# A change to a kernel

A Trainium2 kernel in raw Bass. Each change is traced through the code before it is run; then its result is given, and at the end why.

## The inputs

From the reference program:

~~~python
D_MODEL = 1024
BATCH = 1
SEQ = 256
DEPTH = 2
MIX_WIDTH = 2 * D_MODEL
RET_WIDTH = MIX_WIDTH // 4
SSD_WIDTH = MIX_WIDTH // 2
FOX_WIDTH = MIX_WIDTH // 4
RET_HEAD_DIM = 128
RET_HEADS = RET_WIDTH // RET_HEAD_DIM
SSD_HEAD_DIM = 64
SSD_HEADS = SSD_WIDTH // SSD_HEAD_DIM
SSD_GROUPS = 2
SSD_STATE = 128
CONV_K = 4
CONV_DIM = SSD_WIDTH + 2 * SSD_GROUPS * SSD_STATE
FOX_HEAD_DIM = 64
FOX_HEADS = FOX_WIDTH // FOX_HEAD_DIM
CHUNK = 128
Q_BLOCK = 128
ROPE_BASE = 10000.0
EPS = 1e-6
IN_SIZES = (RET_WIDTH, RET_WIDTH, RET_WIDTH, RET_WIDTH,
            CONV_DIM, SSD_HEADS, SSD_WIDTH,
            FOX_WIDTH, FOX_WIDTH, FOX_WIDTH, FOX_WIDTH,
            FOX_HEADS)
N_IN = sum(IN_SIZES)
IN_OFFSETS = tuple(int(v) for v in np.cumsum(IN_SIZES)[:-1])
GRID_W = 64
CTX_LEN = 256
CONV_DIM_2 = 512
CONV_K_2 = 31
MLSTM_HEADS = 4
MLSTM_DIM = 1024
MLSTM_HEAD_DIM = MLSTM_DIM // MLSTM_HEADS
MLSTM_CHUNK = 64
M_INIT = -1e30
ATTN_HEADS = 8
ATTN_KV_HEADS = 2
def setup_inputs(seed=0):
    out = dict(first_inputs(seed))
    for name, value in second_inputs(seed + 1).items():
        if name != "x":
            out[name + "_2"] = value
    return out
def setup_inputs(seed=0):
    import zlib
    import numpy as np
    out = dict(_drawn_inputs(seed))
    spreads = {}
    factors = {'norm_g': 5.324,
     'conv_b': 6.723,
     'd_skip': 9.439,
     'ssd_norm_g': 8.0,
     'b_forget': 3.666,
     'norm1_w_2': 7.552,
     'norm2_w_2': 6.51,
     'branch_gate_b_2': 8.0,
     'conv_dw_b_2': 8.0,
     'conv_ln_w_2': 8.0,
     'conv_ln_b_2': 8.0,
     'mlstm_norm_w_2': 8.0,
     'q_norm_w_2': 8.0,
     'k_norm_w_2': 8.0,
     'ffn_conv_b_2': 7.051}
    for name, (base, spread) in spreads.items():
        noise = np.random.default_rng([zlib.crc32(name.encode()), seed]).standard_normal(out[name].shape)
        drawn = base * np.exp(spread * noise) if base else spread * noise
        out[name] = jnp.asarray(drawn.astype(out[name].dtype))
    for name, factor in factors.items():
        out[name] = (out[name] * factor).astype(out[name].dtype)
    return out
~~~

## The kernel

This version passes the check below. Parts that the changes do not touch are left out, as marked.

~~~python
from contextlib import ExitStack
import numpy as np
import concourse.bass as bass
from concourse import mybir
F32 = mybir.dt.float32
F32R = mybir.dt.float32r
I32 = mybir.dt.int32
ALU = mybir.AluOpType
ACT = mybir.ActivationFunctionType
AX_X = mybir.AxisListType.X
P = 128
D = 1024
KT = D // P
SEQ = 256
CTX = 256
DEPTH = 2
# ... lines 17 to 34 left out
TT = CTX + SEQ
DW_K, DW_T = 31, 4
# ... lines 37 to 113 left out
        at = 0
# ... lines 115 to 129 left out
        at, n = SMALL[name]
# ... lines 131 to 197 left out
    def whole(name, a, l, c0, r0=0, nk=KT, n=256):
# ... lines 199 to 226 left out
        for b, (name, nk) in enumerate((("w_conv_out_2", 4), ("w_attn_out_2", 4), ("w_mlstm_out_2", 8))):
# ... lines 228 to 273 left out
    places, prior, ahead_of_kept = [], [], {}
# ... lines 275 to 294 left out
    def step(self, *names):
        self.n += 1
        for name in names:
            self.found[name] = (self.key, self.n)
        return self.sems[self.key], 1
    def wait_ge(self, sem, value):
        if self.seen.get(id(sem), 0) < value:
            self.eng.wait_ge(sem, value)
            self.seen[id(sem)] = value
def program(nc, w, out, known):
# ... lines 305 to 307 left out
    with ctx:
        def sb(name, shape, dt=F32):
            return ctx.enter_context(nc.sbuf_tensor(name, shape, dt))
        ps = ctx.enter_context(nc.psum_tensor("ps", [P, 8, 512], F32))
        xcT = sb("xcT", [P, KT, TT])
        def under(shape, at=0):
            with ExitStack() as inner:
                if at:
                    inner.enter_context(nc.sbuf_tensor(f"ahead_{len(laid)}_{at}", [P, at], F32))
                return inner.enter_context(nc.sbuf_tensor(f"parts_{len(laid)}_{at}", shape, F32R))
# ... lines 318 to 336 left out
        mod1 = sb("mod1", [P, DEPTH, 24])
# ... lines 338 to 380 left out
        arena = sb("arena", [P, N_ARENA])
# ... lines 382 to 397 left out
        def col(group, name):
            at = 0
            for x, n in PARAM_ROWS[group]:
                if x == name:
                    return cols[:, GROUPS.index(group), at:at + n]
                at += n
            raise KeyError(name)
        ident, ones = const("ident"), const("ones")
# ... lines 406 to 439 left out
        A.at = RETP_AT + 4 * SEQ
        rstd = A(5, SEQ // 4)
        X = Carve(xpad_at)
# ... lines 443 to 463 left out
        B = Carve()
        glup_at = B.at
        glup = B(DW_T, 2, SEQ + DW_K - 1)
        B.at += -B.at % LINE
        assert B.at == CACC_AT
        cacc = B(DW_T, TT)
# ... lines 470 to 478 left out
        aq = B(4, TT)
        ak_at = B.at
        ak = B(TT)
        kdup = B(2, TT)
# ... lines 483 to 490 left out
        a_nm, a_sum = B(4), B(4)
# ... lines 492 to 495 left out
        assert M.at <= glup_at + 2 * 2 * (SEQ + DW_K - 1)
        T = Carve(pb_at)
        g_x = T(4, TT, parts=ROWS)
        g_e = T(2, TT, parts=ROWS)
        g_c = T(2, TT, parts=ROWS)
        sqt = Carve(pb_at)(8, 512)
# ... lines 502 to 508 stand in the diff
        sgt = Carve(mv_at)(2, 2, TT)
        mtmp = Carve(mv_at + 2048)(2, TT)
        mv_sq = Carve(glup_at)(4, TT)
        mo_low = Carve(ak_at)(4, TT)
        def m_tok(hd, t):
            return mq[:, 2 * hd + t // 2, t % 2 * M_DH:(t % 2 + 1) * M_DH]
# ... lines 515 to 528 left out
        block = ctx.enter_context(nc.Block())
# ... lines 530 to 564 left out
        def when(name):
            if known is None:
                return sems["pe"], 0
            key, value = known[name]
            return sems[key], value
        @block.sync
        def _(sync):
# ... lines 572 to 578 left out
            def load_slot(n):
# ... lines 580 to 586 left out
                for nk, c0, nn, src, *place in parts:
                    k0, p0, p1 = (place + [0, 0, P][len(place):])[0:3]
                    load(f"ring{place_of[n]}", slot_view(name)[p0:p1, k0:k0 + nk, c0:c0 + nn], src, ("slot", name))
            load("c_row", c_row[:, 0, :], w["c_row"][0:1, :].to_broadcast([P, D]), "c_row")
# ... lines 591 to 598 left out
            load("small", posi, w["positions"][0:1, :].to_broadcast([P, SEQ]), "small")
            first_main = len(ada_first) + 2
            load_slot(first_main)
            for n in range(first_main + 1, len(slots)):
# ... lines 603 to 612 left out
                if slots[n][0] == ("z", 0, 0):
                    for vector in (1, 2):
                        load("c_rows", c_row[:, vector, :], w["c_row"][vector:vector + 1, :].to_broadcast([P, D]), "c_rows")
# ... lines 616 to 619 left out
        @block.tensor
        def _(tensor):
# ... lines 622 to 625 left out
            def unit(name, banks=None):
                banks = banks or rotation[0]
                b = banks[turn_of.get(banks, 0) % len(banks)]
                turn_of[banks] = turn_of.get(banks, 0) + 1
                if bank_owner[b] is not None:
                    pe.wait_ge(*when(("read", bank_owner[b])))
                bank_owner[b] = name
                units[name] = b
                return ps[:, b, :]
# ... lines 635 to 637 left out
            def mm(o, a, b, first=True, last=True):
                return tensor.matmul(o, a, b, start=first, stop=last)
# ... lines 640 to 692 left out
            def first_layer(l):
# ... lines 694 to 805 left out
                def ssd_decay(h):
                    u = unit(("ssdb", l, h), DECAY_BANKS)
                    pe.wait_ge(*when(("row_parts", l)))
                    mm(u[:, 0:CAUSAL], row_pick[0:ROWS, h:h + 1].to_broadcast([ROWS, P]), row_parts).then_inc(*pe.step(("full", ("ssdb", l, h))))
# ... lines 810 to 846 left out
                def fox_turn(h):
# ... lines 848 to 852 left out
                    tensor.transpose(u[:, SEQ:CAUSAL], s[:, SEQ:CAUSAL], ident).then_inc(*pe.step(("full", ("foxt", l, h))))
# ... lines 854 to 935 left out
            def second_layer(l):
# ... lines 937 to 949 left out
                ak_bank, av_bank = (unit((part, l), None if l else (b,)) for part, b in (("ak", 3), ("av", 4)))
                def keys(e, tiles):
# ... lines 952 to 955 left out
                    if e and k == KT - 1:
                        i.then_inc(*pe.step(("full", ("ak", l))))
# ... lines 958 to 1021 left out
                for g in range(4):
                    u = unit(("mg", l, g))
                    pe.wait_ge(*when(("g_raw", l)))
                    for at in range(0, ROWS, 32):
                        i = mm(u[at:at + 32, :], ident[0:16, g * 4:g * 4 + 32], g_raw)
                    i.then_inc(*pe.step(("full", ("mg", l, g))))
                project("mk", 4, 0, 1)
                project("aq", 2, lo)
                def qk_blocks(t):
                    return range(lo // P if t else 0, 4)
                def qk_sums(tiles):
                    u = unit(("qksum", l)) if tiles[0] == 0 else ps[:, units[("qksum", l)], :]
                    for t in tiles:
                        pe.wait_ge(*when(("aqsq", l, t - 1) if t else ("aksq", l)))
                        for b in qk_blocks(t):
                            at = (4 * t + b) * 2
                            i = mm(u[:, at:at + 2], qk_sq(t)[:, b * P:(b + 1) * P], const("blk"))
                    if tiles[-1] == 4:
# ... lines 1040 to 1059 stand in the diff
                project_strip("mq", 1, lo, ahead_of_lows=lambda: qk_sums((4,)))
                project_slot("mq", 1, lo)
                qk_spread()
                project_slot("mq", 2, lo)
                qk_turn()
                project_slot("mq", 3, lo)
                u = unit(("mcol", l))
                pe.wait_ge(*when(("g_row", l, 0)))
                pe.wait_ge(*when(("g_row", l, 1)))
                for d in range(2):
                    for b in range(4):
                        at = (d * 4 + b) * 4
                        tensor.transpose(u[:, at:at + 4], g_c[0:4, d, b * P:(b + 1) * P], ident[0:4, 0:4])
                        i = tensor.transpose(u[:, 32 + at:36 + at], g_x[0:4, 2 * d + 1, b * P:(b + 1) * P], ident[0:4, 0:4])
                i.then_inc(*pe.step(("full", ("mcol", l))))
                streams = [(CTX, TT)] if lo else [(0, CTX), (CTX, TT)]
                jobs = [(h, c0, nk) for c0, nk in streams for h in range(A_HEADS)]
                def att_scores(n):
# ... lines 1078 to 1084 stand in the diff
                    for b in range(2):
                        for e in range(2):
                            part = slice(e * 64, (e + 1) * 64)
                            u = ps[:, units[("atts", l, n + e, b)], 0:nk]
                            mm(u, aq[part, h // 2, c0 + b * P:c0 + (b + 1) * P], ak[part, 0:nk]).then_inc(*pe.step(("full", ("atts", l, n + e, b))))
                def att_turn(n):
                    h, c0, nk = jobs[n]
                    for b in range(2):
                        u = unit(("attt", l, n, b), TURN_BANKS)
                        pe.wait_ge(*when(("attp", l, n, b)))
                        for kb in range(nk // P):
                            i = tensor.transpose(u[:, kb * P:(kb + 1) * P], att_p[:, n % 2, b, kb * P:(kb + 1) * P], ident)
                        i.then_inc(*pe.step(("full", ("attt", l, n, b))))
                def att_values(n):
                    h, c0, nk = jobs[n]
                    unit(("atto", l, h // 2, c0), ATTO_BANKS)
# ... lines 1101 to 1104 left out
                    for kb in range(nk // P):
                        for e in range(2):
                            u = ps[e * 64:(e + 1) * 64, units[("atto", l, h // 2, c0)], 0:SEQ]
                            i = mm(u, av[:, kb, e * 64:(e + 1) * 64], att_pT[:, (n + e) % 4, kb, :], kb == 0, kb == nk // P - 1)
                    i.then_inc(*pe.step(("attv", l, n // 2), ("full", ("atto", l, h // 2, c0))))
# ... lines 1110 to 1147 left out
                def m_rows(hd, d):
                    u = unit(("ma", l, hd, d))
                    sel = row_pick[0:ROWS, hd:hd + 1].to_broadcast([ROWS, P])
# ... lines 1151 to 1161 left out
                def m_turn(t):
# ... lines 1163 to 1165 left out
                    for b in range(lo // P, 4):
                        i = tensor.transpose(u[:, b * P:(b + 1) * P], m_tok(hd, b)[:, k * P:(k + 1) * P], ident)
# ... lines 1168 to 1189 left out
                for t in range(DW_T):
                    pe.wait_ge(*when(("cacc", l, t)))
                    i = mm(u[:, lo:TT], ones.to_broadcast([P, P]), cacc[:, t, lo:TT], t == 0, t == DW_T - 1)
# ... lines 1193 to 1201 left out
                for t in range(DW_T):
                    pe.wait_ge(*when(("lnsq", l, t)))
                    i = mm(u[:, lo:TT], ones.to_broadcast([P, P]), mv_sq[:, t, lo:TT], t == 0, t == DW_T - 1)
# ... lines 1205 to 1308 left out
        def bank(name):
            return ps[:, units[name], :]
        def full(name):
            return ("full", name)
        def read(name):
            return ("read", name)
        @block.scalar
        def _(scalar):
# ... lines 1317 to 1333 left out
            def first_layer(l):
# ... lines 1335 to 1373 left out
                if l == 0:
                    scalar.activation(nega[:, :], nega[:, :], ACT.Exp).then_inc(*a.step("expa"))
                for s in range(2):
                    high_parts(one, half_no[("xbc", l, 0), s])
                    a.wait_ge(*when(full(("fv", l, s))))
                    scalar.activation(fv[:, :, s * 256:(s + 1) * 256], bank(("fv", l, s)).rearrange("p (a b) -> p a b", a=2), ACT.Copy).then_inc(*a.step(("fv", l, s), read(("fv", l, s))))
                def convolved(*tiles):
                    for t in tiles:
                        a.wait_ge(*when(("conv", l, t)))
                        scalar.activation(xconv[:, t, :], xconv[:, t, :], ACT.Silu, bias=col(g1, "conv_b")[:, t:t + 1]).then_inc(*a.step(("xconv", l, t)))
                a.wait_ge(*when("zeros"))
                for s in range(6):
# ... lines 1386 to 1391 left out
                    scalar.activation(xpad[:, 2 * s:2 * s + 2, CONV_K - 1:], bank(("xbc", l, s)).rearrange("p (a b) -> p a b", a=2), ACT.Copy).then_inc(*a.step(("xpad", l, s), read(("xbc", l, s))))
                    convolved(*CONVOLVED.get(("xbc", s), ()))
                for part, dst, scale in (("rq", q1, 1.0), ("rk", k1, RET_DH ** -0.5)):
                    for s in range(2):
# ... lines 1396 to 1400 left out
                        scalar.activation(dst[:, 2 * s:2 * s + 2, :].rearrange("p a b -> p (a b)"), bank((part, l, s)), ACT.Copy, scale=scale).then_inc(*a.step(("raw" + part[1], l, s), read((part, l, s))))
                        convolved(*CONVOLVED.get((part, s), ()))
                for s in range(2):
                    high_parts(one, half_no[("fq", l, s), 1] + 2)
                    a.wait_ge(*when(full(("fq", l, s))))
                    scalar.activation(fqT[:, 2 * s:2 * s + 2, :], bank(("fq", l, s)).rearrange("p (a b) -> p a b", a=2), ACT.Copy, scale=FOX_DH ** -0.5).then_inc(*a.step(("fq", l, s), read(("fq", l, s))))
                convolved(*CONVOLVED["fq", 1])
                for s in range(2):
                    high_parts(one, half_no[("fk", l, s), 1] + 2)
                    a.wait_ge(*when(full(("fk", l, s))))
                    scalar.activation(fkT[:, 2 * s:2 * s + 2, :], bank(("fk", l, s)).rearrange("p (a b) -> p a b", a=2), ACT.Copy).then_inc(*a.step(("fk", l, s), read(("fk", l, s))))
                for b in range(2):
                    for half in range(2):
                        a.wait_ge(*when(full(("xst", l, b, half))))
                        a.wait_ge(*when(("roped", l, "k", 1)))
                        scalar.activation(xs_tok[:, b, half * 512:(half + 1) * 512], bank(("xst", l, b, half)), ACT.Copy).then_inc(*a.step(("xst", l, b, half), read(("xst", l, b, half))))
                for i2 in range(2):
                    a.wait_ge(*when(("reto", l, i2)))
                    scalar.activation(k1[:, 2 * i2:2 * i2 + 2, :], q1[:, 2 * i2:2 * i2 + 2, :], ACT.Square).then_inc(*a.step(("retsq", l, i2)))
# ... lines 1420 to 1425 left out
                def ssd_exp(h):
                    a.wait_ge(*when(("ssdd", l, h)))
                    scalar.activation(ssd_e[:, h % 4, :], ssd_e[:, h % 4, :], ACT.Exp).then_inc(*a.step(("ssde", l, h)))
                def u_done(t):
                    a.wait_ge(*when(("u", l, t)))
                    a.wait_ge(*when(("retv", l, RET_HEADS - 1)))
                    scalar.activation(mixed_high(t), mixed[:, t, :], ACT.Copy, scale=col(g1, "ssd_norm_g")[:, t:t + 1]).then_inc(*a.step(("h_high", "wo1", l, t)))
                    scalar.activation(xconv[:, t, :], mixed[:, t, :], ACT.Square).then_inc(*a.step(("usq", l, t)))
# ... lines 1434 to 1444 left out
                def fox_exps(h):
# ... lines 1446 to 1448 left out
                    scalar.activation(s[:, 0:P], s[:, 0:P], ACT.Exp, scale=-1.0, bias=fox_nm[:, hb, 0:1], accum_out=fox_sum[:, hb, 0:1]).then_inc(*a.step())
                    scalar.activation(s[:, P:CAUSAL], s[:, P:CAUSAL], ACT.Exp, scale=-1.0, bias=fox_nm[:, hb, 1:2], accum_out=fox_sum[:, hb, 1:2]).then_inc(*a.step(("foxe", l, h)))
# ... lines 1451 to 1461 left out
                scalar.activation(last_gate, bank(("fg", l, 1)), ACT.Copy).then_inc(*a.step(("fg_raw", l), read(("fg", l, 1))))
                def mixed_highs(*tiles):
                    for t in tiles:
                        a.wait_ge(*when(("mixed", l, t)))
                        scalar.activation(mixed_high(t), mixed[:, t, :], ACT.Copy).then_inc(*a.step(("h_high", "wo1", l, t)))
                for h in range(FOX_HEADS):
# ... lines 1468 to 1472 left out
                    scalar.activation(fox_pT[:, h % 2, :], bank(("foxt", l, h))[:, 0:CAUSAL], ACT.Copy).then_inc(*a.step(("foxpT", l, h), read(("foxt", l, h))))
                    high_parts(mixing, half_no[("wo", 1, l, 0, 0), 0] + h + 2)
                    if h == 3:
                        a.wait_ge(*when(full(("ssdr", l))))
                        scalar.activation(rms1, bank(("ssdr", l))[:, 0:SEQ], ACT.Copy).then_inc(*a.step(("ssdr", l), read(("ssdr", l))))
                    if h == 1:
# ... lines 1479 to 1481 left out
                        scalar.activation(ret, u[:, 0:SEQ], ACT.Sqrt, scale=1.0 / RET_DH, bias=eps).then_inc(*a.step())
                        scalar.activation(ssd, u[:, SEQ:SEQ + SEQ // 4], ACT.Sqrt, scale=1.0 / D, bias=eps).then_inc(*a.step(("rstd_root", l), read(("stats", l))))
# ... lines 1484 to 1500 left out
            def modulate(l, i2, e, tiles):
                c0, st = ((0, 1), (CTX, 0))[e]
                a.wait_ge(*when(("gain2", l, i2)))
                for t in tiles:
                    a.wait_ge(*when(("xn2", l, i2, t, e)))
                    x = normed(l, i2)[:, t, c0:c0 + SEQ]
                    scalar.activation(x, x, ACT.Identity, scale=gain2[:, l, i2, t, st:st + 1], bias=mod2[:, l, i2 * 24 + t, st:st + 1]).then_inc(*a.step(("h2", l, i2, t) if e else ("h2", l, i2, t, 0)))
            def result_squares(tiles):
                for t in tiles:
                    a.wait_ge(*when(("x1", DEPTH - 1, t)))
                    scalar.activation(xconv[:, t, :], xT[:, t, :], ACT.Square).then_inc(*a.step(("sqf", t)))
                    scalar.activation(x_gained[:, t, :], xT[:, t, :], ACT.Square, scale=col("p0", "final_g")[:, t:t + 1]).then_inc(*a.step(("sqg", t)))
# ... lines 1513 to 1515 left out
            for t in range(KT):
                scalar.activation(ctx_sq[:, t, :], xcT[:, t, 0:CTX], ACT.Square).then_inc(*a.step(("sqc", t)))
# ... lines 1518 to 1525 left out
            scalar.activation(rms1[:, 0:64], rms1[:, 0:64], ACT.Sqrt, scale=1.0 / D, bias=const("eps_eps")).then_inc(*a.step("rootg"))
            rms_root("ssqf", rms1[:, 128:192], D, "rootf", 0, 64)
            def second_layer(l):
                lo = 0 if l < DEPTH - 1 else CTX
                streams = [(CTX, 0)] if lo else [(CTX, 0), (0, 1)]
                g2 = f"p2a_{l}"
                def square(i2, t, c0, c1, added, name):
                    a.wait_ge(*when(added))
                    scalar.activation(normed(l, i2)[:, t, c0:c1], xcT[:, t, c0:c1], ACT.Square).then_inc(*a.step(name))
                def half_root(i2, e):
                    rows = slice(64 * e, 64 * e + 64)
                    a.wait_ge(*when(full(("ssq2", l, i2, e))))
                    scalar.activation(rr[rows, 0, 0:P], bank(("ssq2", l, i2))[rows, 0:P], ACT.Sqrt, scale=1.0 / D, bias=eps[rows, :]).then_inc(*a.step(("root2", l, i2, e), *([read(("ssq2", l, i2))] if e else [])))
# ... lines 1539 to 1553 left out
                def norm(i2, lo, streams):
# ... lines 1555 to 1567 left out
                    for t in range(KT):
                        a.wait_ge(*when(("xn2", l, i2, t)))
                        for n, (c0, st) in enumerate(streams):
                            scalar.activation(normed(l, i2)[:, t, c0:c0 + 256], normed(l, i2)[:, t, c0:c0 + 256], ACT.Identity, scale=gain2[:, l, i2, t, st:st + 1], bias=mod2[:, l, i2 * 24 + t, st:st + 1]).then_inc(*a.step(("h2", l, i2, t)))
                    high_parts(*((("mix", l), half_no[("cug", l, 0), 1]) if i2 == 0 else (("up", l), half_no[("upg", l, 0), 1])))
                norm(0, 0, [(CTX, 0), (0, 1)])
                a.wait_ge(*when(full(("ak", l))))
                scalar.activation(ak, bank(("ak", l)), ACT.Copy).then_inc(*a.step(("akraw", l), read(("ak", l))))
                a.wait_ge(*when(full(("av", l))))
                scalar.activation(av.rearrange("p a b -> p (a b)"), bank(("av", l)), ACT.Copy).then_inc(*a.step(("av", l), read(("av", l))))
                mix = ("mix", l)
                for s in range(2):
                    for j in range(2):
# ... lines 1581 to 1583 left out
                        if t >= 2:
                            a.wait_ge(*when(("glu", l, t - 2)))
# ... lines 1586 to 1590 left out
                scalar.activation(g_raw, bank(("mgraw", l))[0:16, :], ACT.Copy).then_inc(*a.step(("g_raw", l), read(("mgraw", l))))
                def keys(t):
                    high_parts(mix, half_no[("mk", l, t // 2), t % 2] + 2)
                    a.wait_ge(*when(full(("mk", l, t))))
                    scalar.activation(mk[:, t, :], bank(("mk", l, t)), ACT.Copy, scale=M_DH ** -0.5).then_inc(*a.step(("mk", l, t), read(("mk", l, t))))
                keys(0)
                keys(1)
                for g in range(4):
                    a.wait_ge(*when(full(("mg", l, g))))
                    scalar.activation(g_x[:, g, :], bank(("mg", l, g))[0:ROWS, :], ACT.Identity, bias=mgb[:, l, g:g + 1]).then_inc(*a.step(("g_x", l, g), read(("mg", l, g))))
                a.wait_ge(*when(("g_x", l, 3)))
                for d in range(2):
                    scalar.activation(g_e[:, d, :], g_x[:, 2 * d + 1, :], ACT.Abs).then_inc(*a.step(("g_abs", l)))
                a.wait_ge(*when(("g_abs", l)))
                for d in range(2):
                    scalar.activation(g_e[:, d, :], g_e[:, d, :], ACT.Exp, scale=-1.0).then_inc(*a.step(("g_exp", l)))
                a.wait_ge(*when(("g_exp", l)))
                for d in range(2):
# ... lines 1609 to 1623 stand in the diff
                    scalar.activation(mq[:, t, lo:TT], bank(("mq", l, t))[:, lo:TT], ACT.Copy).then_inc(*a.step(("mq", l, t), read(("mq", l, t))))
                    if t == 1:
                        a.wait_ge(*when(full(("qksum", l))))
                        u = bank(("qksum", l))[:, 0:40].rearrange("p (a b c) -> p a b c", a=5, b=4)
                        scalar.activation(qk_r[:, 0], u[:, 0], ACT.Sqrt, scale=1.0 / A_DH, bias=eps).then_inc(*a.step())
                        scalar.activation(qk_r[:, 1:5, lo // P:4], u[:, 1:5, lo // P:4], ACT.Sqrt, scale=1.0, bias=const("eps64")).then_inc(*a.step(("qk_root", l), read(("qksum", l))))
                    if t >= 4:
                        for name in ahead_of_kept[l]:
                            a.wait_ge(*when(("used", name)))
                        for k in range(2 * t - 8, 2 * t - 6):
                            a.wait_ge(*when(("h_high", "mix", l, k)))
                            scalar.activation(h_keep[:, k, :], high_parts_of("mix", l)[:, k, :].bitcast(F32), ACT.Copy).then_inc(*a.step(("h_high", "back", l, k)))
                high_parts(("back", l), half_no[("mv", l, 1), 0])
                def values(quarter):
                    s, b2, b = quarter // 4, quarter // 2 % 2, quarter % 2
                    if b:
                        a.wait_ge(*when(full(("mv", l, s, b2))))
                        scalar.activation(mv[:, 2 * b2:2 * b2 + 2, s, 0:M_DH], bank(("mv", l, s, b2)).rearrange("p (a b) -> p a b", a=2), ACT.Copy).then_inc(*a.step(("mv", l, s, b2), read(("mv", l, s, b2))))
# ... lines 1642 to 1644 left out
                jobs = [(h, c0, nk) for c0, nk in att for h in range(A_HEADS)]
                a.wait_ge(*when(("a_row", l, 0)))
                a.wait_ge(*when(("a_row", l, 1)))
                a.wait_ge(*when(("mcol", l)))
                a.wait_ge(*when(("aqrope", l, 1)))
                a.wait_ge(*when(("akrope", l)))
                def exps(n):
                    h, c0, nk = jobs[n]
                    for b in range(2):
# ... lines 1654 to 1660 stand in the diff
                        a.wait_ge(*when(full(("attt", l, n, b))))
                        if n >= 4:
                            a.wait_ge(*when(("attv", l, n // 2 - 2)))
                        scalar.activation(att_pT[:, n % 4, 0:nk // P, b * P:(b + 1) * P], bank(("attt", l, n, b))[:, 0:nk].rearrange("p (a b) -> p a b", b=P), ACT.Copy).then_inc(*a.step(("attpT", l, n, b), read(("attt", l, n, b))))
                def score_highs(hd, tiles=range(2)):
                    if hd:
                        a.wait_ge(*when(full(("ms", l, hd - 1, 3))))
                    for k in tiles:
# ... lines 1669 to 1671 left out
                        scalar.activation(mk_high[:, k, :], mk[:, t, :], ACT.Copy).then_inc(*a.step())
                        scalar.activation(mq_high[hd][:, k, lo:TT], mq[:, t, lo:TT], ACT.Copy).then_inc(*a.step(("ms_high", l, t)))
# ... lines 1674 to 1689 left out
                scalar.activation(m_cols[:, 2:4], m_cols[:, 2:4], ACT.Exp, scale=-1.0).then_inc(*a.step(("em", l)))
                def squares(hd):
# ... lines 1692 to 1694 left out
                    for t in range(lo // P, 4):
                        x = (em, rr[:, 1, :])[t // 2][:, t % 2 * M_DH:(t % 2 + 1) * M_DH]
                        scalar.activation(x, m_tok(hd, t), ACT.Square, accum_out=m_sq[:, t, hd:hd + 1]).then_inc(*a.step(("mhsq", l, hd)))
                for hd in range(M_HEADS):
                    for d in range(2):
                        for s in range(4):
                            a0, a1 = m_range(d, s, lo)
                            a.wait_ge(*when(("md", l, hd, d, s)))
                            scalar.activation(pbuf[:, d, s, a0:a1], pbuf[:, d, s, a0:a1], ACT.Exp, scale=-1.0).then_inc(*a.step(("me", l, hd, d, s)))
# ... lines 1704 to 1716 left out
                scalar.activation(m_sq[:, lo // P:4], m_sq[:, lo // P:4], ACT.Sqrt, scale=1.0 / M_DH, bias=eps).then_inc(*a.step(("mhroot", l)))
                a.wait_ge(*when(("mhr", l)))
                for hd in range(M_HEADS):
                    for t in range(lo // P, 4):
                        scalar.activation(m_tok(hd, t), m_tok(hd, t), ACT.Copy, scale=m_sq[:, t, hd:hd + 1]).then_inc(*a.step(("mhs", l, hd)))
                    if hd == 1:
                        high_parts(("back", l), half_no[("bg", l, 0, 1), 1])
                for t in range(DW_T):
                    a.wait_ge(*when(("mhs", l, M_HEADS - 1)))
                    a.wait_ge(*when(("lnc", l, t)))
                    scalar.activation(mv_sq[:, t, lo:TT], cacc[:, t, lo:TT], ACT.Square).then_inc(*a.step(("lnsq", l, t)))
                def branch_gate(n):
# ... lines 1729 to 1734 left out
                    scalar.activation(sgt[:, n // 2 % 2, n % 2, lo:TT], bank(("bg", l, b, t))[:, lo:TT], ACT.Sigmoid, bias=col(g2, "branch_gate_b_2")[:, gate * KT + t:gate * KT + t + 1]).then_inc(*a.step(("bgs", l, b, t), read(("bg", l, b, t))))
# ... lines 1736 to 1738 left out
                for t in range(DW_T):
                    a.wait_ge(*when(("lnn", l, t)))
                    scalar.activation(cacc[:, t, lo:TT], cacc[:, t, lo:TT], ACT.Silu, scale=col(g2, "conv_ln_w_2")[:, t:t + 1], bias=col(g2, "conv_ln_b_2")[:, t:t + 1]).then_inc(*a.step(("ln", l, t)))
# ... lines 1742 to 1755 left out
                def down_highs(tiles, *free):
                    for ready in free:
                        a.wait_ge(*when(ready))
                    for t in tiles:
                        a.wait_ge(*when(("act", l, t)))
                        scalar.activation(down_high[l][t][:, lo:TT], act[:, t, lo:TT], ACT.Copy).then_inc(*a.step(("h_high", "down", l, t)))
                for s in range(11):
                    for part, name in enumerate(("upa", "upg")):
                        for j in range(2):
# ... lines 1765 to 1776 left out
                            scalar.activation(o, bank((name, l, t))[:, lo:TT].rearrange("p (a b) -> p a b", b=SEQ), ACT.Copy).then_inc(*a.step(("upad", l, s, part, j), read((name, l, t))))
                            if first_tap_on_scalar(part, lo):
# ... lines 1779 to 1782 left out
                                w0, bias = col(f"p2c_{l}", "ffn_conv_w_2:0")[:, at:at + 1], col(f"p2d_{l}", "ffn_conv_b_2")[:, at:at + 1]
                                o = upc[:, s % 2, part, j, lo:TT].rearrange("p (a b) -> p a b", b=SEQ)
                                scalar.activation(o, upad[:, s % 2, part, j, views[0][0]:2, 0:SEQ], ACT.Identity, scale=w0, bias=bias).then_inc(*a.step(("uc0", l, part, t)))
# ... lines 1786 to 1800 left out
        @block.gpsimd
# ... lines 1802 to 1819 left out
        def _(vector):
# ... lines 1821 to 1843 left out
            def ada_tile(slot, j):
                _, blk, l, s = slot
                t, place = 2 * s + j, slot_view(slot)[:, j, :]
                bias = col(f"p1_{l}", "b_ada") if blk == 1 else col(f"p2a_{l}", "ada_b_2")
# ... lines 1848 to 1850 left out
                for stream in streams:
# ... lines 1852 to 1858 left out
                    vector.tensor_tensor_reduce(out=place if last else ada_dot[:, :], in0=place, in1=c_row[:, stream, :], scale=1.0, scalar=bias[:, t:t + 1], op0=ALU.mult, op1=ALU.add, accum_out=o).then_inc(*v.step(*([("mod", blk, l, t), ("used", slot)] if last else [dotted[-1]])))
# ... lines 1860 to 2171 left out
            def half_norm(l, i2, add):
# ... lines 2173 to 2176 left out
                def scale(e, tiles):
# ... lines 2178 to 2188 left out
                scale(0, range(4, KT))
                root(1)
                scale(1, range(KT))
# ... lines 2192 to 2206 left out
            def second_layer(l):
# ... lines 2208 to 2210 left out
                g2 = f"p2a_{l}"
# ... lines 2212 to 2226 left out
                def first_norm():
                    v.wait_ge(*when(full(("nb", 0, 0))))
                    v.wait_ge(*when(("sqg", KT - 1)))
                    final_g = col("p0", "final_g")
# ... lines 2231 to 2262 left out
                def glu(t):
                    v.wait_ge(*when(("sigg", l, t)))
                    v.wait_ge(*when(full(("cua", l, t))))
                    vector.tensor_tensor(glup[:, t, first:2, side:side + SEQ], bank(("cua", l, t))[:, lo:TT].rearrange("p (a b) -> p a b", b=SEQ), (em, dn)[t % 2][:, lo:TT].rearrange("p (a b) -> p a b", b=SEQ), ALU.mult).then_inc(*v.step(("glu", l, t), read(("cua", l, t))))
                taps_done = [0]
                def taps(n):
                    for m in range(taps_done[0], min(taps_done[0] + n, DW_T * DW_K)):
                        t, k = m // DW_K, m % DW_K
                        o = cacc[:, t, lo:TT].rearrange("p (a b) -> p a b", b=SEQ)
                        wk = col(f"p2b_{l}", "conv_dw_w_2")[:, k * DW_T + t:k * DW_T + t + 1]
                        x = glup[:, t, first:2, k:k + SEQ]
                        if k == 0:
                            v.wait_ge(*when(("glu", l, t)))
                            vector.tensor_scalar(o, x, wk, col(g2, "conv_dw_b_2")[:, t:t + 1], ALU.mult, ALU.add).then_inc(*v.step(("dw", l, t, k)))
# ... lines 2277 to 2280 left out
                def gate_sums(*directions):
                    for d in directions:
# ... lines 2283 to 2286 left out
                        def scan(o, x, op0, op1, start, name):
                            for n, r in enumerate(runs):
                                length = TT if d == 0 else SEQ
                                data0 = one_col[0:ROWS].to_broadcast([ROWS, length]) if op0 == ALU.mult else x[:, r]
# ... lines 2291 to 2320 left out
                glu(0)
                low_part(mix_half + 4)
                glu(1)
# ... lines 2324 to 2327 left out
                glu(2)
                taps(4)
                low_part(mix_half + 8)
                glu(3)
# ... lines 2332 to 2337 left out
                for n in range(16, 27):
                    low_part(mix_half + n)
                    if n < 18:
                        gate_sums(n - 16)
                    if n == 23:
                        gate_rows()
                    if n == 24:
                        v.wait_ge(*when(("qk_root", l)))
# ... lines 2346 to 2357 stand in the diff
                axc, axs = const("axc"), const("axs")
                v.wait_ge(*when(full(("rk2", l))))
                rk = rotq[:, 0, :]
                vector.tensor_tensor(rk, bank(("rk2", l))[:, 0:SEQ], axs, ALU.mult).then_inc(*v.step(("rk_s", l), read(("rk2", l))))
                vector.tensor_tensor(ak[:, CTX:TT], ak[:, CTX:TT], axc, ALU.mult).then_inc(*v.step(("rk_c", l)))
                v.wait_ge(*when(("rk_c", l)))
                vector.tensor_tensor(ak[:, CTX:TT], ak[:, CTX:TT], rk, ALU.add).then_inc(*v.step(("akrope", l)))
                for i2 in range(2):
                    two = lambda x: x.rearrange("p (a b) -> p a b", a=1).to_broadcast([P, 2, SEQ])
                    x = aq[:, 2 * i2:2 * i2 + 2, CTX:TT]
# ... lines 2368 to 2376 left out
                vector.tensor_copy(m_cols, bank(("mcol", l))[:, 0:64].rearrange("p (a b c) -> p a b c", a=4, b=4)).then_inc(*v.step(("mcol", l), read(("mcol", l))))
                att = [(CTX, TT)] if lo else [(0, CTX), (CTX, TT)]
                jobs = [(h, c0, nk) for c0, nk in att for h in range(A_HEADS)]
                def att_max(n):
                    h, c0, nk = jobs[n]
                    for b in range(2):
                        at = 2 * (n % 2) + b
# ... lines 2384 to 2390 stand in the diff
                        at = 2 * (n % 2) + b
                        v.wait_ge(*when(("atte", l, n, b)))
                        vector.reciprocal(a_sum[:, at:at + 1], a_sum[:, at:at + 1]).then_inc(*v.step(("attr", l, n, b)))
                        v.wait_ge(*when(("attr", l, n, b)))
                        vector.tensor_scalar(att_p[:, n % 2, b, 0:nk], att_p[:, n % 2, b, 0:nk], a_sum[:, at:at + 1], None, ALU.mult, ALU.bypass).then_inc(*v.step(("attp", l, n, b)))
                def att_out(n):
                    h, c0, nk = jobs[n]
                    v.wait_ge(*when(full(("atto", l, h // 2, c0))))
                    vector.tensor_copy(aq[:, h // 2, c0:c0 + SEQ], bank(("atto", l, h // 2, c0))[:, 0:SEQ]).then_inc(*v.step(("att", l, h // 2, c0), read(("atto", l, h // 2, c0))))
# ... lines 2400 to 2494 left out
                for t in range(DW_T):
                    vector.tensor_tensor(cacc[:, t, lo:TT], cacc[:, t, lo:TT], dn[:, lo:TT], ALU.subtract).then_inc(*v.step(("lnc", l, t)))
                for t in range(KT):
                    v.wait_ge(*when(full(("mht", l, 2 * (t // 2) + 1))))
                    v.wait_ge(*when(("mo", l, t)))
                    vector.scalar_tensor_tensor(out=mq[:, t, lo:TT], in0=bank(("mht", l, t))[:, lo:TT], scalar=col(g2, "mlstm_norm_w_2")[:, t:t + 1], in1=mo_gate(t)[:, lo:TT], op0=ALU.mult, op1=ALU.mult).then_inc(*v.step(("mh", l, t), read(("mht", l, t))))
# ... lines 2501 to 2503 left out
                v.wait_ge(*when(("lnsq", l, DW_T - 1)))
                for t in range(DW_T):
                    vector.tensor_tensor(cacc[:, t, lo:TT], cacc[:, t, lo:TT], rr[:, 0, lo:TT], ALU.mult).then_inc(*v.step(("lnn", l, t)))
                v.wait_ge(*when(("mh", l, KT - 1)))
                v.wait_ge(*when(("lnsq", l, DW_T - 1)))
                v.wait_ge(*when(full(("lnq", l))))
                def branch_parts(part, x, t0, high, low):
                    v.wait_ge(*when(("lnn", l, DW_T - 1)))
                    for k in range(4):
                        t = t0 + k
                        for ready in [("att", l, t, c0) for c0, _ in streams] if part == "att" else [("mh", l, t)]:
# ... lines 2515 to 2518 left out
                for t in range(DW_T):
# ... lines 2520 to 2528 left out
                for b in range(3):
                    for t in range(KT):
# ... lines 2531 to 2537 left out
                        if n == 2:
                            branch_parts("att", aq, 0, att_highs[l], att_low)
# ... lines 2540 to 2569 left out
                for t in range(KT):
# ... lines 2571 to 2575 left out
                    for n, (c0, st) in enumerate(streams):
                        x = xcT[:, t, c0:c0 + SEQ]
                        vector.scalar_tensor_tensor(out=x, in0=bank(("wo2", l, t))[:, c0:c0 + SEQ], scalar=mod2[:, l, 16 + t, st:st + 1], in1=x, op0=ALU.mult, op1=ALU.add).then_inc(*v.step(("x2", l, 0, t), read(("wo2", l, t))))
# ... lines 2579 to 2591 left out
                for s in range(11):
                    for part, name in enumerate(("a", "g")):
                        for j in range(2):
# ... lines 2595 to 2606 left out
                            bias = col(f"p2d_{l}", "ffn_conv_b_2")[:, at:at + 1]
                            if not first_tap_on_scalar(part, lo):
                                vector.tensor_scalar(o, x[:, :, 0:SEQ], w0, bias, ALU.mult, ALU.add).then_inc(*v.step(("uc0", l, part, t)))
# ... lines 2610 to 2648 left out
    at = lambda n: min(16, n * 16 // jobs + 1) if n else 0
# ... lines 2650 to 2689 left out
~~~

## The check

Each version is built for the chip and then run in the instruction-level simulator with its race detector on. The run must end, and the outputs must be finite and agree with the reference within bounds. A version can fail by a data race, a semaphore race, a deadlock, NaN or inf, wrong values, a read of memory that it has not written, or a refusal by the build. The simulator fills memory that was never written with NaN and refuses most reads of bytes that still belong to an earlier tile.

## Change 1, to the kernel above

~~~diff
--- before.py
+++ after.py
@@ -502,7 +502,7 @@
         att_p = Carve(pb_at)(2, 2, 512)
         att_pT = Carve(pb_at + 2048)(4, 4, SEQ)
         rotq = Carve(EM_AT)(4, SEQ)
-        qk_r = kdup[:, 1, 0:40].rearrange("p (a b c) -> p a b c", a=5, b=4)
+        qk_r = mod1.rearrange("p l t -> p (l t)")[:, 0:40].rearrange("p (a b c) -> p a b c", a=5, b=4)
         def qk_sq(t):
             return (kdup[:, 0, :], em, dn, rr[:, 0, :], rr[:, 1, :])[t]
         merged = mk
@@ -1040,20 +1040,18 @@
                         i.then_inc(*pe.step(("full", ("qksum", l))))
                 def qk_spread():
                     pe.wait_ge(*when(("qk_r", l)))
-                    for t in range(5):
-                        u = unit(("qkb", l, t))
-                        for b in qk_blocks(t):
-                            for e in range(2):
-                                i = mm(u[e * 64:(e + 1) * 64, b * P:(b + 1) * P], qk_r[:, t, b, e:e + 1].to_broadcast([P, 64]), ident)
-                        i.then_inc(*pe.step(("full", ("qkb", l, t))))
+                    u = unit(("qkb", l))
+                    for b in range(4):
+                        for e in range(2):
+                            i = mm(u[e * 64:(e + 1) * 64, b * P:(b + 1) * P], qk_r[:, 0, b, e:e + 1].to_broadcast([P, 64]), ident)
+                    i.then_inc(*pe.step(("full", ("qkb", l))))
                 def qk_turn():
                     u = unit(("rk2", l))
                     pe.wait_ge(*when(("aknorm", l)))
                     mm(u[:, 0:SEQ], const("rotb"), ak[:, CTX:TT]).then_inc(*pe.step(("full", ("rk2", l))))
                     for i2 in range(2):
                         u = unit(("rq2", l, i2))
-                        pe.wait_ge(*when(("aqnorm", l, 2 * i2)))
-                        pe.wait_ge(*when(("aqnorm", l, 2 * i2 + 1)))
+                        pe.wait_ge(*when(("aqraw", l, 2 * i2 + 1)))
                         mm(u, const("rotb"), aq[:, 2 * i2:2 * i2 + 2, CTX:TT]).then_inc(*pe.step(("full", ("rq2", l, i2))))
                 project_strip("mq", 0, lo, ahead_of_last=lambda: qk_sums((0, 1)))
                 qk_sums((2, 3))
@@ -1078,7 +1076,7 @@
                     h, c0, nk = jobs[n]
                     pe.wait_ge(*when(("akrope", l)))
                     pe.wait_ge(*when(("aqrope", l, h // 4)))
-                    pe.wait_ge(*when(("aqnorm", l, h // 2)))
+                    pe.wait_ge(*when(("aqraw", l, h // 2)))
                     for b in range(2):
                         for e in range(2):
                             unit(("atts", l, n + e, b), SCORE_BANKS)
@@ -1609,15 +1607,13 @@
                     scalar.activation(g_e[:, d, :], g_e[:, d, :], ACT.Ln, bias=1.0).then_inc(*a.step(("g_log", l, d)))
                 for t in range(2, KT):
                     keys(t)
+                a.wait_ge(*when(("glu", l, DW_T - 1)))
+                scalar.activation(qk_sq(0), ak, ACT.Square).then_inc(*a.step(("aksq", l)))
                 for t in range(4):
                     high_parts(mix, half_no[("aq", l, t // 2), t % 2] + 2)
                     a.wait_ge(*when(full(("aq", l, t))))
-                    scalar.activation(aq[:, t, lo:TT], bank(("aq", l, t))[:, lo:TT], ACT.Copy).then_inc(*a.step(("aqraw", l, t), read(("aq", l, t))))
-                a.wait_ge(*when(("aqraw", l, 3)))
-                a.wait_ge(*when(("glu", l, DW_T - 1)))
-                scalar.activation(qk_sq(0), ak, ACT.Square).then_inc(*a.step(("aksq", l)))
-                for t in range(4):
-                    scalar.activation(qk_sq(t + 1)[:, lo:TT], aq[:, t, lo:TT], ACT.Square).then_inc(*a.step(("aqsq", l, t)))
+                    scalar.activation(aq[:, t, lo:TT], bank(("aq", l, t))[:, lo:TT], ACT.Copy, scale=col(g2, "q_norm_w_2")).then_inc(*a.step(("aqraw", l, t)))
+                    scalar.activation(qk_sq(t + 1)[:, lo:TT], bank(("aq", l, t))[:, lo:TT], ACT.Square).then_inc(*a.step(("aqsq", l, t), read(("aq", l, t))))
                 for t in range(KT):
                     high_parts(("back", l), half_no[("mq", l, t // 2), t % 2] + 2)
                     a.wait_ge(*when(full(("mq", l, t))))
@@ -1654,7 +1650,7 @@
                         a.wait_ge(*when(("attm", l, n, b)))
                         if n >= 2:
                             a.wait_ge(*when(full(("attt", l, n - 2, b))))
-                        scalar.activation(att_p[:, n % 2, b, 0:nk], bank(("atts", l, n, b))[:, 0:nk], ACT.Exp, bias=a_nm[:, 2 * (n % 2) + b:2 * (n % 2) + b + 1], accum_out=a_sum[:, 2 * (n % 2) + b:2 * (n % 2) + b + 1]).then_inc(*a.step(("atte", l, n, b), read(("atts", l, n, b))))
+                        scalar.activation(att_p[:, n % 2, b, 0:nk], bank(("atts", l, n, b))[:, 0:nk], ACT.Exp, scale=qk_r[:, 1 + h // 2, c0 // P + b, h % 2:h % 2 + 1], bias=a_nm[:, 2 * (n % 2) + b:2 * (n % 2) + b + 1], accum_out=a_sum[:, 2 * (n % 2) + b:2 * (n % 2) + b + 1]).then_inc(*a.step(("atte", l, n, b), read(("atts", l, n, b))))
                 def turned(n):
                     h, c0, nk = jobs[n]
                     for b in range(2):
@@ -2346,12 +2342,9 @@
                         vector.reciprocal(qk_r[:, 0], qk_r[:, 0]).then_inc(*v.step())
                         vector.reciprocal(qk_r[:, 1:5, lo // P:4], qk_r[:, 1:5, lo // P:4]).then_inc(*v.step(("qk_r", l)))
                     early_taps(4)
-                for t in range(5):
-                    c0 = lo if t else 0
-                    x = ak if t == 0 else aq[:, t - 1, lo:TT]
-                    v.wait_ge(*when(full(("qkb", l, t))))
-                    v.wait_ge(*when(("aksq", l) if t == 0 else ("aqsq", l, t - 1)))
-                    vector.scalar_tensor_tensor(out=x, in0=x, scalar=col(g2, "k_norm_w_2" if t == 0 else "q_norm_w_2"), in1=bank(("qkb", l, t))[:, c0:TT], op0=ALU.mult, op1=ALU.mult).then_inc(*v.step(("aknorm", l) if t == 0 else ("aqnorm", l, t - 1), read(("qkb", l, t))))
+                v.wait_ge(*when(full(("qkb", l))))
+                v.wait_ge(*when(("aksq", l)))
+                vector.scalar_tensor_tensor(out=ak, in0=ak, scalar=col(g2, "k_norm_w_2"), in1=bank(("qkb", l)), op0=ALU.mult, op1=ALU.mult).then_inc(*v.step(("aknorm", l), read(("qkb", l))))
                 for n in range(27, 29):
                     low_part(mix_half + n)
                     early_taps(0 if lo else 4)
@@ -2384,7 +2377,10 @@
                         v.wait_ge(*when(full(("atts", l, n, b))))
                         if n >= 2:
                             v.wait_ge(*when(("atte", l, n - 2, b)))
-                        vector.tensor_reduce(a_nm[:, at:at + 1], bank(("atts", l, n, b))[:, 0:nk], AX_X, ALU.max, negate=True).then_inc(*v.step(("attm", l, n, b)))
+                        vector.tensor_reduce(a_nm[:, at:at + 1], bank(("atts", l, n, b))[:, 0:nk], AX_X, ALU.max, negate=True).then_inc(*v.step(("attmax", l, n)))
+                    v.wait_ge(*when(("attmax", l, n)))
+                    m, block = a_nm[:, 2 * (n % 2):2 * (n % 2) + 2], c0 // P
+                    vector.tensor_tensor(m, m, qk_r[:, 1 + h // 2, block:block + 2, h % 2], ALU.mult).then_inc(*v.step(("attm", l, n, 0), ("attm", l, n, 1)))
                 def att_prob(n):
                     h, c0, nk = jobs[n]
                     for b in range(2):
~~~

### Trace

1. Hunks, in order.
   - `qk_r` moves from `kdup[:, 1, 0:40]` to the first 40 words of `mod1`.
   - PE `qk_spread`: five `("qkb", l, t)` units become one `("qkb", l)` for keys, and `qk_turn` waits on `aqraw` instead of `aqnorm`.
   - PE `att_scores`: `aqnorm` becomes `aqraw`.
   - ACT: `aksq` goes ahead of the query loop. Queries are copied with scale `q_norm_w_2`, squares are read from the PSUM bank, and `read(("aq", l, t))` moves to the square.
   - ACT `exps`: adds a `scale` taken from `qk_r`.
   - DVE: the five-trip norm loop becomes keys only.
   - DVE `att_max`: steps `attmax`, then multiplies two columns of `a_nm` by `qk_r` and steps both `attm` names.

2. `mod1 = sb("mod1", [P, DEPTH, 24])` holds 48 fp32 words per partition and is contiguous, so `[:, 0:40]` fits, and 5*4*2 = 40. Does `mod1` still hold live data? It serves the first block. `result_squares` waits `("x1", DEPTH - 1, t)`, and only after it do `rootg`/`rootf` and the second layers come, which use `mod2` and `gain2`. The first write of `qk_r` waits `full(("qksum", l))`. That depends on projections of a norm of `xcT`, hence on the final `x1` adds of first layer 1. Every earlier reader of `mod1` lies behind that chain, and no second-layer line printed reads it.

3. Is the algebra kept? Before, `aq` became q*w*r, where r is the reciprocal of `Sqrt(sum + eps64)` per token and head. The rotation mixes feature rows of one token in one head, so r, constant over those rows, passes through. w is still applied before the rotation, by the ACT copy. The sum of squares must omit w: the new square reads `bank(("aq", l, t))`, not `aq`, so it is raw. The 1/8 folded in through `eps64` stays in r, because `qk_r[:, 1:5]` is produced as before.

4. Indices in `exps`. Score row p of job n and block b is query c0 + b*128 + p. `qk_sums` puts token block b of tile t at column (4t+b)*2+e, so `qk_r[:, 1 + h // 2, c0 // P + b, h % 2]` is the right column.
   - l=0, n=0: h=0, c0=0, columns [1,0,0] and [1,1,0].
   - Middle, n=8: h=0, c0=256, blocks 2 and 3.
   - Last, n=15: h=7, tile index 4, block 3, e=1.
   - For l=1, lo=256 and only blocks 2 and 3 are rooted and inverted; c0=256 asks only for 2 and 3.
   
   The operand is `[P, 1]` fp32. The Trainium skill, in "ScalarE: Activation LUTs", allows scale and bias both as per-partition pointers before the function.

5. The maximum. `tensor_reduce(... negate=True)` gives -max(raw). r is positive, so times r it equals -max(r*raw), and exp(scale*x+bias) peaks near 1. `m` is `a_nm[:, 2*(n%2):+2]`, and the other operand is `qk_r[:, 1+h//2, block:block+2, h%2]`, also `[P, 2]`. The DVE may take both from SBUF; both start at partition 0, so the different-quadrant hazard does not arise.

6. Same-engine hazard in `att_max`: a DVE read after a DVE write needs a semaphore, as the Trainium skill's "VectorE: DVE Perf Modes" measures. `step(("attmax", l, n))` runs for b=0 and b=1, and the name keeps the later count. `v.wait_ge(*when(("attmax", l, n)))` covers both reductions. For `qk_r`, PE waits `("qk_r", l)` and then steps `full(("qkb", l))`, which DVE waits for before the keys. The reciprocals have therefore completed.

7. Does ACT see `qk_r`? `exps` waits `attm`, a later count on the DVE semaphore, behind those reciprocals. Can `a_nm` be overwritten early? Reductions for n>=2 wait `("atte", l, n - 2, b)` for each b before writing that column, and the multiply comes after both. Can `attm(n,0)`, now needing both blocks, deadlock? PE issues all four score matmuls of a pair together. `atte(n-2,1)` lies earlier in ACT order than `exps(n)` and depends on nothing of job n. No cycle.

8. Next layer: can the ACT root for l=1 overwrite `qk_r` while l=0 readers remain? The ACT readers are in ACT order with their completions consumed by DVE. The DVE readers precede the attention output that feeds `x2` and the next norm. The root waits on `qksum` for l=1, which lies behind that.

9. ACT order around squares. `em` and `dn` are read by `glu`; the wait on `("glu", l, DW_T - 1)` now precedes every square, including `qk_sq(1)` = `em` and `qk_sq(2)` = `dn`. Could that wait hang? `glu(3)` on DVE follows `low_part(mix_half + 8)`, and ACT has already issued the sigmoids and the high parts needed for all key tiles. Nothing printed ahead of `glu(3)` on DVE needs an `aq` bank.

10. The squares formerly followed `full(("aq", l, 3))`, which lies behind low parts issued after `gate_sums(0)` and `gate_sums(1)`. Do those use `em`, `dn`, `rr` or `kdup[:, 0]` as scratch? The gate arrays visible in `Carve(pb_at)` are `g_x`, `g_e`, `g_c`; the body of the scans is left out, so this stays a small open risk.

11. Bank release: PE reuse of an `aq` bank waits `read(("aq", l, t))`, now stepped by the square, the second ACT reader; the copy is earlier in the strict ACT queue. A single `qkb` unit shifts the rotation by four, but `unit` waits on the `bank_owner` of whichever bank it takes. Units after it (`mq`, `rk2`, `rq2`, `mcol`) fall on earlier units whose readers do not wait on them in printed lines.

12. `rq2` waits only `("aqraw", l, 2 * i2 + 1)`. ACT steps tile 2*i2 earlier on the same semaphore, so both tiles are covered. The rope writer on DVE touches `aq[:, ..., CTX:TT]`; its waits stand in lines left out. For keys the matching code relies on `full(("rk2", l))`, and `full(("rq2", ...))` would carry the ACT copy's completion the same way. In `att_scores` the context stream reads columns 0:256, which the ACT copy writes, and `aqraw` for h//2 guards them.

13. Key path: `qk_spread` fills all 512 columns of one bank from `qk_r[:, 0, b, e]`, blocks 0 to 3. `qk_r[:, 0]` is rooted over all four blocks. The DVE multiply waits `full(("qkb", l))` and `aksq`, so the raw `ak` has been squared before its overwrite.

14. Weighing: the arithmetic is equivalent, and each moved or new access closes on a printed wait. The riskiest new access is the `exps` read of `qk_r` in `mod1`, closed by the wait on `("attm", l, n, b)`. The remaining doubt is scratch use in the left-out gate lines and the left-out rope waits. A pass is the forecast.

Verdict before the run: it passes the check (chance of passing: 83 in 100).

### Result

The version passed the check. It also gave the right result on a Trainium2 chip.

## Why change 1 passed

A near version failed with a data race:

~~~text
RaceCondition: Single-core race (core 0)
WRITE(parts_5_19328) without proper synchronization with prior op READ(arena) which is Activation instruction #543, but this WRITE is only synchronized with Activation instructions through #537.
Prior Instruction I-16341 : ACT Activation wait:S[dve_steps]>=1004 out=[dt.float32@arena_set+20864:[[27040, 128], [1, 256]], dt.float32@arena_set+27012:[[27040, 128], [1, 1]]] in=[dt.float32@ps_set:[[4096, 128], [1, 256]], dt.float32@arena_set+27008:[[27040, 128], [1, 1]], dt.float32@arena_set+19864:[[27040, 128], [1, 1]], 0] func=ActivationFunctionType.Exp  update:S[act_steps]++1
[cut]
~~~

From that version to this one:

~~~diff
--- before.py
+++ after.py
@@ -503,5 +503,5 @@
         att_pT = Carve(pb_at + 2048)(4, 4, SEQ)
         rotq = Carve(EM_AT)(4, SEQ)
-        qk_r = kdup[:, 1, 0:40].rearrange("p (a b c) -> p a b c", a=5, b=4)
+        qk_r = mod1.rearrange("p l t -> p (l t)")[:, 0:40].rearrange("p (a b c) -> p a b c", a=5, b=4)
         def qk_sq(t):
             return (kdup[:, 0, :], em, dn, rr[:, 0, :], rr[:, 1, :])[t]
~~~

The change keeps `qk_r` alive much longer. Before, its last printed reader was PE in `qk_spread`, and the attention itself used no `qk_r`. Now `exps` reads it as `scale=qk_r[:, 1 + h // 2, c0 // P + b, h % 2:h % 2 + 1]`, and `att_max` multiplies by it, for every job.

The line that makes this safe is the first hunk: `qk_r` lies in `mod1`, a separate tensor of 48 words per partition that holds the 40 words needed. The old place, `kdup[:, 1, 0:40]`, is in the arena, whose words are reused.

The near version differs only in that line. Its message names the pair: an ACT Exp, #543, with bias at `arena_set+27008`, accumulator at 27012 and a third operand at 19864, against a write of `parts_5_19328`. That write was ordered with ACT only through #537. The third operand is the new scale. The declaration of `parts_5_19328` is not printed. Likely it is a store of matmul parts laid over the arena from word 19328, whose waits were fitted to the old, earlier end of `kdup`.

The rule comes from the message and the code: before an engine overwrites reused words, their last reader on each engine needs to be covered by a wait or an explicit drain. In the kernel before the change no Exp read `qk_r`, so that write had no such reader to race.

The trace in hindsight. The trace checked the new home of `qk_r` (step 2), its indices (step 4) and that its values are ready (steps 6 and 7), and named the `exps` read as riskiest. It closed that read only with the `attm` wait, which orders the read after the write of `qk_r`. It never asked who overwrites the old `kdup` words while attention runs, the danger the move to `mod1` removes; step 2 asked only about old data in `mod1`, and step 8 only about the next layer's root. Steps 9, 10, 11 and 12 rested partly on left-out lines: the DVE order before `glu(3)`, gate scratch, bank rotation and rope waits. The pass settles them for the simulator, and the chip run gave the right result.

To carry over. When a small value gains later readers, check what next overwrites the memory under it and whether that write waits for the new last reader, not only whether the value is ready in time.
